# A change to a kernel

A Trainium2 kernel in Tile for eight cores. Each change is traced through the code before it is run; then its result is given, and at the end why.

## The inputs

From the reference program:

~~~python
D_MODEL = 1024
BATCH = 1
SEQ = 512
DEPTH = 1
DEC_BATCH = 1
DEC_SEQ = 2048
PAST_LEN = 128
N_MEM = 256
BRANCH_W = 512
N_BRANCH = 3
EPS = 1e-6
GLA_HEADS = 4
GLA_DK = 64
GLA_DV = 128
GLA_RANK = 16
GLA_TAU = 16.0
GLA_CHUNK = 64
GLA_Q = GLA_HEADS * GLA_DK
GLA_V = GLA_HEADS * GLA_DV
DIFF_HEADS = 4
DIFF_HD = 64
DIFF_DV = 2 * DIFF_HD
DIFF_QK = DIFF_HEADS * 2 * DIFF_HD
DIFF_V = DIFF_HEADS * DIFF_DV
Q_BLOCK = 128
CROSS_HEADS = 4
CROSS_HD = 128
CROSS_Q = CROSS_HEADS * CROSS_HD
SPLITS = (GLA_Q, GLA_Q, GLA_V, 2 * GLA_RANK, BRANCH_W,
          DIFF_QK, DIFF_QK, DIFF_V, BRANCH_W,
          CROSS_Q, BRANCH_W, N_BRANCH * D_MODEL)
IN_COLS = GLA_Q * 2 + GLA_V + 2 * GLA_RANK + BRANCH_W + DIFF_QK * 2 + DIFF_V + BRANCH_W + CROSS_Q + BRANCH_W + N_BRANCH * D_MODEL
kernel_name = "hybrid_gla_diffattn_memxattn_encoder"
_drawn_inputs = setup_float32
def setup_float32(seed: int = 0) -> dict:
    key = jax.random.key(0)
    ks = jax.random.split(key, 17)
    f32 = jnp.float32
    nrm = lambda k, s: jax.random.normal(k, s, f32)
    return {
        "x_prompt": nrm(ks[0], (BATCH, SEQ, D_MODEL)),
        "x_sample": nrm(ks[1], (DEC_BATCH, DEC_SEQ, D_MODEL)),
        "mem_prompt": nrm(ks[2], (BATCH, N_MEM, D_MODEL)),
        "mem_sample": nrm(ks[3], (DEC_BATCH, N_MEM, D_MODEL)),
        "norm_g": 1.0 + 0.02 * nrm(ks[4], (DEPTH, D_MODEL)),
        "w_in": nrm(ks[5], (DEPTH, D_MODEL, IN_COLS)) * D_MODEL ** -0.5,
        "gla_gate_w2": nrm(ks[6], (DEPTH, 2, GLA_RANK, GLA_Q)) * GLA_RANK ** -0.5,
        "gla_gate_b": 0.1 * nrm(ks[7], (DEPTH, 2, GLA_Q)),
        "gla_norm_g": 1.0 + 0.02 * nrm(ks[8], (DEPTH, GLA_DV)),
        "diff_lambda": 0.1 * nrm(ks[9], (DEPTH, 4, DIFF_HD)),
        "diff_norm_g": 1.0 + 0.02 * nrm(ks[10], (DEPTH, DIFF_DV)),
        "mem_norm_g": 1.0 + 0.02 * nrm(ks[11], (DEPTH, D_MODEL)),
        "w_mem_kv": nrm(ks[12], (DEPTH, D_MODEL, 2 * CROSS_Q)) * D_MODEL ** -0.5,
        "w_branch": nrm(ks[13], (DEPTH, N_BRANCH, BRANCH_W, D_MODEL)) * BRANCH_W ** -0.5,
        "w_out": nrm(ks[14], (DEPTH, D_MODEL, D_MODEL)) * D_MODEL ** -0.5,
        "final_norm_g": 1.0 + 0.02 * nrm(ks[15], (D_MODEL,)),
    }
def setup_float32(seed=0):
    import zlib
    import numpy as np
    out = dict(_drawn_inputs(seed))
    spreads = {}
    factors = {'norm_g': 3.57,
     'gla_gate_b': 4.502,
     'gla_norm_g': 8.0,
     'diff_lambda': 8.0,
     'diff_norm_g': 8.0,
     'mem_norm_g': 8.0,
     'final_norm_g': 2.859}
    for name, (base, spread) in spreads.items():
        noise = np.random.default_rng([zlib.crc32(name.encode()), seed]).standard_normal(out[name].shape)
        drawn = base * np.exp(spread * noise) if base else spread * noise
        out[name] = __import__('jax').numpy.asarray(drawn.astype(out[name].dtype))
    for name, factor in factors.items():
        out[name] = (out[name] * factor).astype(out[name].dtype)
    return out
def setup_inputs():
    return {k: jnp.asarray(v).astype(jnp.bfloat16) for k, v in setup_float32(0).items()}
~~~

## The kernel

This version passes the check below. Parts that the changes do not touch are left out, as marked.

~~~python
import math
from collections import deque
from contextlib import ExitStack
from functools import partial
import ml_dtypes
import numpy as np
import concourse.bass as bass
import concourse.tile as tile
from concourse import mybir
F32 = mybir.dt.float32
BF16 = mybir.dt.bfloat16
FP16 = mybir.dt.float16
ALU = mybir.AluOpType
ACTF = mybir.ActivationFunctionType
AX = mybir.AxisListType
NCORE = 8
EPS = 1e-6
LAMBDA_INIT = 0.8 - 0.6 * math.exp(0.0)
OFF = dict(gq=0, gk=256, gv=512, glr=1024, za=1056, dq=1568, dk=2080, dv=2592,
           zb=3104, cq=3616, zc=4128, gate=4640)
TILES = [(0, 64), (64, 128), (192, 128)]
VW = 130
KW = 2560 + 320
AUG1 = 57
KR = (71, 128)
UNIT = 32.0
AROWS = 7
def input_shard_spec():
    ax = ("core_a", "core_b", "hbm")
    return {
        "x_prompt": (None, ax, None),
        "x_sample": (None, ax, None),
        "mem_prompt": (None, ax, None),
        "mem_sample": (None, ax, None),
    }
# ... lines 36 to 45 left out
        for ti in range(3):
# ... lines 47 to 55 left out
    at = np.zeros((NCORE, AROWS, KW), np.float32)
# ... lines 57 to 89 left out
def kernel(tc, ins, outs):
# ... lines 91 to 99 left out
    gd1 = nc.dram_tensor("gd1", [8, 128, 1280], FP16)
    gd4 = nc.dram_tensor("gd4", [8, 128, 3 * 520], FP16)
    gd2 = nc.dram_tensor("gd2", [8, 128, 256], FP16)
    gd5 = nc.dram_tensor("gd5", [8, 32, 1024], FP16)
    gys = nc.dram_tensor("gy", [8, 128, 1024], BF16)
    gd3 = nc.dram_tensor("gd3", [8, 128, 520], F32)
# ... lines 106 to 109 left out
    cc = ces.enter_context(tc.collective(replica_groups=groups, sems=6,
                                        shared_outs=[gd1[:], gd4[:], gd5[:], gd2[:], gd3[:], gys[:]]))
    csem = list(cc.sems)
    cp = es.enter_context(tc.tile_pool(name="const", bufs=1))
    wp = es.enter_context(tc.tile_pool(name="wts", bufs=6))
    pp = es.enter_context(tc.tile_pool(name="persist", bufs=1))
    sm = es.enter_context(tc.tile_pool(name="small", bufs=4))
    wk = es.enter_context(tc.tile_pool(name="work", bufs=2))
    ps = es.enter_context(tc.tile_pool(name="ps", bufs=3, space=bass.MemoryType.PSUM))
    def ptile(tag, bufs):
        def f(shape, dt=F32):
            return ps.tile(shape, dt, tag=tag, name=tag, bufs=bufs)
        return f
    pmm, pst, pmx = ptile("mm", 2), ptile("st", 3), ptile("mx", 2)
    psa = es.enter_context(tc.tile_pool(name="psa", bufs=1, space=bass.MemoryType.PSUM))
    accb = psa.tile([128, 3, VW], F32, name="accb")
    nacc = [0]
    def pacc(shape):
        k = nacc[0] % 3
        nacc[0] += 1
        return accb[:, k, :]
    mp = es.enter_context(tc.tile_pool(name="mem", bufs=1))
    def M(name, shape, dt, off):
        return mp.tile(shape, dt, name=name, tag=name, offset=off, bufs=1)
    A_KT = (0, 23040)
    A_VS, A_VP, A_ND, A_NDP, A_QA, L0 = 46080, 62720, 66880, 71232, 72256, 75328
    UZ0 = L0 + 43520
    mhalf = cp.tile([128, 4], F32, name="mhalf")
    nc.vector.memset(mhalf[:], -0.5)
    warm = cp.tile([128, 4], F32, name="warm")
    nc.scalar.activation(warm[:], mhalf[:], ACTF.Square)
    xt = M("xt", [128, 3, 1024], BF16, A_VS)
    memt = M("memt", [64, 1024], BF16, L0 + 25600)
    for t in (1, 2):
        nc.sync.dma_start(out=xt[:, t, :], in_=ins["x_sample"][0, (t - 1) * 128:t * 128, :])
    nc.sync.dma_start(out=xt[0:64, 0, :], in_=ins["x_prompt"][0])
    vec = cp.tile([22, 128], BF16, name="vec")
    nc.sync.dma_start(out=vec[0:8, :], in_=ins["norm_g"][0].rearrange("(k p) -> k p", p=128))
    nc.sync.dma_start(out=vec[8:16, :], in_=ins["mem_norm_g"][0].rearrange("(k p) -> k p", p=128))
    nc.sync.dma_start(out=vec[16:20, :], in_=ins["gla_gate_b"][0].rearrange("i (k p) -> (i k) p", p=128))
    nc.sync.dma_start(out=vec[20:21, :], in_=ins["gla_norm_g"][:, :])
    nc.sync.dma_start(out=vec[21:22, :], in_=ins["diff_norm_g"][:, :])
    w_in = ins["w_in"][0]
    class Wt:
        def __init__(self, src, ncol):
            self.b = []
            for c in range(0, ncol, 256):
                t = wp.tile([128, 8, 256], BF16, tag="w", name="w")
                nc.sync.dma_start(out=t[:], in_=src[:, c:c + 256].rearrange("(k p) c -> p k c", p=128))
                self.b.append(t)
        def col(self, k, c, m):
            return self.b[c // 256][:, k, c % 256:c % 256 + m]
    def w_at(nm, ncol=512, extra=0):
        return Wt(w_in[:, OFF[nm] + extra:OFF[nm] + extra + ncol], ncol)
    ch = cp.tile([128, chf_np.shape[1]], FP16, name="ch")
    nc.scalar.dma_start(out=ch[:], in_=chf_d[:])
    cb = cp.tile([128, cbf_np.shape[1]], BF16, name="cb")
    nc.scalar.dma_start(out=cb[:], in_=cbf_d[:])
    I = cb[:, 0:128]
    MFB = cb[:, 128:384].rearrange("p (d t) -> p d t", d=2)
    RESET = cb[:, 384:704]
    IH = ch[:, 0:128]
    D = ch[:, 128:256]
    QAC = ch[:, 256:640].rearrange("p (q c) -> p q c", q=3)
    wdk = w_at("dk")
    wdv = w_at("dv")
    def rstd_of(ssq, n, dim):
        k = ssq.shape[1]
        y = sm.tile([128, 4], F32, tag="rstd", name="rstd")
        nc.gpsimd.tensor_scalar(y[:n, 0:k], ssq, 1.0 / dim, EPS, ALU.mult, ALU.add)
        nc.gpsimd.tensor_tensor(y[:n, 0:k], y[:n, 0:k], mhalf[:n, 0:k], ALU.pow)
        return y
    hT = pp.tile([128, 8, 320], FP16, name="hT")
    mT = M("memT", [128, 8, 64], FP16, L0 + 15872)
    def norm_h(src, n):
        junk = wk.tile([128, 1024], BF16, tag="junk", name="junk", bufs=1)
        ssq = sm.tile([128, 1], F32, tag="ssq", name="ssq")
        nc.scalar.activation(junk[:n], src, ACTF.Square, accum_out=ssq[:n])
        r = rstd_of(ssq[:n], n, 1024)
        h = M("hm", [128, 1024], FP16, L0 + 23552)
        nc.vector.tensor_scalar(h[:n], src, r[:n, 0:1], None, ALU.mult)
        return h
    def norm_t(h, n, gcol, dst):
        tp = pst([128, 8, 128], FP16)
        for k in range(8):
            nc.tensor.transpose(tp[:, k, 0:n], h[:n, k * 128:(k + 1) * 128], IH[:n, :n])
        nc.vector.tensor_tensor(dst, tp[:, :, 0:n],
                                gv32[:, gcol:gcol + 8].unsqueeze(2).broadcast_to([128, 8, n]), ALU.mult)
    ssx = sm.tile([128, 3], F32, name="ssx", bufs=1)
    nc.vector.memset(ssx[64:128, 0:1], 1024.0)
    for ti in (1, 0):
        n = TILES[ti][1]
        jk0 = wk.tile([128, 1024], BF16, tag="junk", name="junk", bufs=1)
# ... lines 203 to 207 left out
    nc.gpsimd.dma_start(out=memt[32:64, :], in_=ins["mem_prompt"][0])
    wlr = M("wlr", [128, 8, 32], BF16, L0 + 11776)
    nc.gpsimd.dma_start(out=wlr[:], in_=w_in[:, OFF["glr"]:OFF["glr"] + 32].rearrange("(k p) c -> p k c", p=128))
    w2z = M("w2z", [32, 2, 256], BF16, L0 + 12288)
    nc.gpsimd.memset(w2z[:], 0.0)
    for i in range(2):
        nc.gpsimd.dma_start(out=w2z[16 * i:16 * i + 16, i, :], in_=ins["gla_gate_w2"][0, i])
    pidp = nc.gpsimd.partition_id()
    rt = cp.tile([128, 24], F32, name="rt")
    nc.gpsimd.dma_start(out=rt[:], in_=rt_d[bass.ds(pidp, 1), :].broadcast_to([128, 24]))
    lp = M("lp", [128, 256], BF16, L0 + 13312)
    nc.gpsimd.dma_start(out=lp[:], in_=ins["diff_lambda"][:, :, :].rearrange("o a b -> o (a b)").broadcast_to([128, 256]))
    gfin = cp.tile([128, 1024], BF16, name="gfin")
    nc.gpsimd.dma_start(out=gfin[:], in_=ins["final_norm_g"][:].unsqueeze(0).broadcast_to([128, 1024]))
    hxs = []
    for ti, (c0, n) in enumerate(TILES):
        h = M(f"hx{ti}", [128, 1024], FP16, 2048 * ti)
        hxs.append(h)
    for ti in (1, 2, 0):
# ... lines 227 to 230 left out
    gv32 = cp.tile([128, 22], F32, name="gv32")
    nc.vector.tensor_copy(gv32[:], vps[:])
    gsc = cp.tile([128, 3], F32, name="gsc")
# ... lines 234 to 236 left out
    for k0 in range(0, 8, 2):
        tp = pst([128, 2, 320], FP16)
        for k in range(2):
            for ti in (1, 2, 0):
                c0, n = TILES[ti]
                nc.tensor.transpose(tp[:, k, c0:c0 + n], hxs[ti][:n, (k0 + k) * 128:(k0 + k + 1) * 128], IH[:n, :n])
        nc.vector.tensor_scalar(hT[:, k0, :], tp[:, 0, :], gv32[:, k0:k0 + 1], None, ALU.mult)
        nc.scalar.mul(hT[:, k0 + 1, :], tp[:, 1, :], gv32[:, k0 + 1:k0 + 2])
    nd = M("nd", [128, 2176], FP16, A_ND)
    ndp = M("ndp", [64, 512], FP16, A_NDP)
    nc.gpsimd.dma_start(out=nd[:], in_=tz_d[:, bass.ds(2048 - 128 - pidp * 256, 2176)])
    nc.gpsimd.dma_start(out=ndp[:], in_=tz_d[0:64, bass.ds(2048 - pidp * 64, 512)])
    QA = M("qa", [128, 4, 3, 128], FP16, A_QA)
# ... lines 250 to 256 left out
        nc.gpsimd.dma_start(out=Kt[i][p0:p0 + AROWS].rearrange("p a c -> p (a c)"),
                            in_=at_d[bass.ds(pidp, 1), :, :].rearrange("o r c -> (o r) c"))
    def proj_fm(wt, c, m=128, ps_=None):
        p = (ps_ or pst)([128, 320])
        for k in range(8):
            nc.tensor.matmul(p[:m, :], lhsT=wt.col(k, c, m), rhs=hT[:, k, :], start=k == 0, stop=k == 7)
        return p
    def proj_tm(wt, c0, n):
        p = pst([128, 512])
        for u in range(2):
            for k in range(8):
                nc.tensor.matmul(p[:n, 256 * u:256 * u + 256], lhsT=hT[:, k, c0:c0 + n], rhs=wt.b[u][:, k, :],
                                 start=k == 0, stop=k == 7)
        return p
    def gather(dst, src):
        sem = csem.pop()
        inc = cc.remote_dma_broadcast_einops(dst[:], src, remote_sem=sem, repeat="R p c -> S R p c")
        cc.wait_inc(sem, inc, acquire=[dst[:]])
    G1 = pp.tile([128, 1280 + 3 * 520], FP16, name="G1")
    G1k = G1[:, 0:1280].rearrange("p (h t) -> p h t", h=4)
    G1v = G1[:, 1280:].rearrange("p (t h c) -> p t h c", t=3, h=4)
    nc.vector.memset(G1[:, 1280:], 1.0)
    for h in range(4):
        p = proj_fm(wdk, h * 128)
        nc.scalar.copy(G1k[:, h, :], p[:])
    gather(gd1, G1[:, 0:1280])
    for ti, (c0, n) in enumerate(TILES):
        p = proj_tm(wdv, c0, n)
        nc.vector.tensor_copy(G1v[:n, ti, :, 0:128], p[:n].rearrange("p (h c) -> p h c", h=4))
    gather(gd4, G1[:, 1280:])
    for i in range(2):
        nc.gpsimd.tensor_copy(Kt[i][64 * i:64 * i + 64, :, 2560:2880], G1k[64 * i:64 * i + 64])
    hmem = norm_h(memt[:], 64)
    wdq = w_at("dq")
    Qt = [pp.tile([128, 4, 320], FP16, name=f"qt{i}") for i in range(2)]
    for h in range(4):
        p = proj_fm(wdq, h * 128)
        s = 0.125 * 4.0 ** (h + 1) / UNIT
        nc.scalar.mul(Qt[0][0:64, h, :], p[0:64, :], s)
        nc.vector.tensor_scalar(Qt[1][64:128, h, :], p[64:128, :], s, None, ALU.mult)
    gvT = M("gvT", [128, 3, 512], BF16, L0)
    nc.gpsimd.memset(gvT[64:128, 0, :], 0.0)
    p = pst([128, 320])
    for k in range(8):
        nc.tensor.matmul(p[:32, :], lhsT=wlr[:, k, :], rhs=hT[:, k, :], start=k == 0, stop=k == 7)
    glrT = M("glrT", [32, 320], BF16, L0 + 14336)
    nc.scalar.copy(glrT[:], p[:32, :])
    gqk = w_at("gq")
    gqT = M("gqT", [128, 2, 320], BF16, L0 + 20992)
    gkT = M("gkT", [128, 2, 320], BF16, L0 + 22272)
    p = proj_fm(gqk, 0)
    nc.scalar.mul(gqT[:, 0, :], p[:], 0.125)
    ab = M("ab", [128, 4, 320], F32, UZ0)
    mn = M("mn", [128, 4, 320], F32, UZ0 + 5120)
    for c in range(4):
        i, hp = c // 2, c % 2
        p = pmx([128, 320])
        nc.tensor.matmul(p[:], lhsT=w2z[:, i, hp * 128:(hp + 1) * 128], rhs=glrT[:], start=True, stop=True)
        b = gv32[:, 16 + c:17 + c]
        nc.scalar.activation(ab[:, c, :], p[:], ACTF.Abs, bias=b)
        nc.vector.tensor_scalar(mn[:, c, :], p[:], b, 0.0, ALU.add, ALU.min)
    abf = ab[:].rearrange("p c t -> p (c t)")
    nc.scalar.activation(abf, abf, ACTF.Exp, scale=-1.0)
    nc.scalar.activation(abf, abf, ACTF.Ln, bias=1.0)
    nc.vector.tensor_tensor(mn[:, 0:2], mn[:, 0:2], ab[:, 0:2], ALU.subtract)
    nc.gpsimd.tensor_tensor(mn[:, 2:4], mn[:, 2:4], ab[:, 2:4], ALU.subtract)
    Bc = M("Bc", [128, 4, 320], F32, UZ0 + 10240)
    for c in (2, 3, 0, 1):
        nc.vector.tensor_tensor_scan(Bc[:, c, :], RESET, mn[:, c, :], 0.0, ALU.mult, ALU.add)
    tot = cp.tile([128, 4, 5], F32, name="tot")
    B4 = Bc[:].rearrange("p c (b t) -> p c b t", t=64)
    nc.vector.tensor_copy(tot[:], B4[:, :, :, 63])
    tot20 = tot[:].rearrange("p c b -> p (c b)")
    def blk(t, i):
        return t[:, 2 * i:2 * i + 2, :].rearrange("p c (b t) -> p (c b) t", t=64)
    def bcast(t):
        return t.unsqueeze(2).broadcast_to([128, 10, 64])
    mid = cp.tile([128, 20], F32, name="mid")
    nc.gpsimd.tensor_tensor(mn[:, 2:4], mn[:, 2:4], Bc[:, 2:4], ALU.subtract)
    nc.gpsimd.tensor_tensor(blk(mn, 0), bcast(tot20[:, 0:10]), blk(Bc, 0), ALU.subtract)
    nc.vector.tensor_copy(mid[:, 0:10], blk(Bc, 0)[:, :, 31])
    nc.vector.tensor_copy(mid[:, 10:20], blk(mn, 1)[:, :, 32])
    nc.vector.tensor_tensor(blk(ab, 0), blk(Bc, 0), bcast(mid[:, 0:10]), ALU.subtract)
    nc.vector.tensor_tensor(blk(ab, 1), blk(mn, 1), bcast(mid[:, 10:20]), ALU.subtract)
    nc.vector.tensor_scalar(abf, abf, 640.0, -640.0, ALU.min, ALU.max)
    nc.gpsimd.tensor_tensor(blk(Bc, 1), blk(mn, 1), bcast(tot20[:, 10:20]), ALU.add)
    p = proj_fm(gqk, 128)
    nc.scalar.mul(gqT[:, 1, :], p[:], 0.125)
    for hp in range(2):
        p = proj_fm(gqk, 256 + hp * 128)
        nc.scalar.copy(gkT[:, hp, :], p[:])
    norm_t(hmem, 64, 8, mT[:])
    R16 = 1.0 / 16.0
    prods = {}
    for nm, srcq, parts, eng in (
            ("ks", gkT, [(mn, 0, R16), (mn, 1, -R16)], nc.vector),
            ("kd", gkT, [(ab, None, -R16)], nc.gpsimd),
            ("qd", gqT, [(ab, None, R16)], nc.gpsimd),
            ("qi", gqT, [(Bc, None, R16)], nc.gpsimd)):
        o = M(nm, [128, 2, 2, 320], BF16, {"ks": UZ0 + 15360, "kd": L0 + 32768, "qd": L0 + 39424, "qi": L0 + 3072}[nm])
        for src, i, sc in parts:
            if i is None:
                nc.scalar.activation(o[:].rearrange("p a b t -> p (a b t)"), src[:].rearrange("p c t -> p (c t)"),
                                     ACTF.Exp, scale=sc)
            else:
                nc.scalar.activation(o[:, i], src[:, 2 * i:2 * i + 2], ACTF.Exp, scale=sc)
        for i in range(2):
            eng.tensor_tensor(o[:, i], o[:, i], srcq[:], ALU.mult)
        prods[nm] = o
    qd, kd, ks, qi = prods["qd"], prods["kd"], prods["ks"], prods["qi"]
    Dt = cp.tile([128, 4, 5], F32, name="Dt")
    nc.scalar.activation(Dt[:], tot[:], ACTF.Exp, scale=R16)
    wcache = {"gv": w_at("gv")}
    for h in range(4):
        for i in range(2):
            q = slice(64 * i, 64 * i + 64)
            nc.sync.dma_start(out=Kt[i][q, h, 512:2560].rearrange("p (r t) -> p r t", r=8), in_=gd1k[q, h, :, 64:320])
    wcache["mk"] = Wt(ins["w_mem_kv"][0][:, 0:512], 512)
    wcache["mv"] = Wt(ins["w_mem_kv"][0][:, 512:1024], 512)
    lpr = M("lpr", [128, 2, 64], F32, L0 + 13824)
    lp4 = lp[:].rearrange("p (a b c) -> p a b c", a=2, b=2)
    nc.vector.tensor_tensor(lpr[:], lp4[:, :, 0, :], lp4[:, :, 1, :], ALU.mult)
    ls = cp.tile([128, 2], F32, name="ls")
    nc.vector.tensor_reduce(ls[:], lpr[:], axis=AX.X, op=ALU.add)
    le = cp.tile([128, 2], F32, name="le")
    nc.scalar.activation(le[:], ls[:], ACTF.Exp)
    lam = cp.tile([128, 1], F32, name="lam")
    nc.vector.scalar_tensor_tensor(lam[:], le[:, 0:1], LAMBDA_INIT, le[:, 1:2], ALU.add, ALU.subtract)
    nlam = cp.tile([128, 1], F32, name="nlam")
    nc.vector.tensor_scalar(nlam[:], lam[:], -1.0, None, ALU.mult)
    Vs = M("vs", [128, 8, 2, 4 * VW], FP16, A_VS)
    Vp = M("vp", [128, 4, 4 * VW], FP16, A_VP)
    def load_vs():
        nc.sync.dma_start(out=Vs[:].rearrange("p r t c -> p r (t c)"), in_=gd4[:, :, 520:1560].rearrange("r p c -> p r c"))
    def load_p():
        nc.gpsimd.tensor_scalar(gfin[:], gfin[:], 32.0, None, ALU.mult)
        for i in range(2):
            for h in range(4):
                q = slice(64 * i, 64 * i + 64)
                nc.sync.dma_start(out=Kt[i][q, h, 0:512].rearrange("p (r t) -> p r t", r=8), in_=gd1k[q, h, :, 0:64])
        for u in range(2):
            nc.sync.dma_start(out=Vp[64 * u:64 * u + 64],
                              in_=gd4[:, 0:64, 0:520].rearrange("(t u) p c -> u p t c", u=2)[u])
    fill = deque()
    def pump(k=1):
        for _ in range(k):
            if fill:
                fill.popleft()()
    cqT = M("cqT", [128, 4, 320], FP16, L0 + 36864)
    uz = M("uz", [128, 12, 320], BF16, UZ0)
    tg = M("tg", [128, 24, 320], BF16, UZ0 + 7680)
    oT = uz
    mode = {"ps": pst}
    def wget(nm, extra=0):
        if (nm, extra) not in wcache:
            wcache[nm, extra] = w_at(nm, 256, extra)
        return wcache[nm, extra]
    def f_cq(h):
        p = proj_fm(wget("cq", 256 * (h // 2)), 128 * (h % 2), ps_=mode["ps"])
        nc.scalar.mul(cqT[:, h, :], p[:], 128.0 ** -0.5)
    def f_z(br, w):
        p = proj_fm(wget(("za", "zb", "zc")[br], 256 * (w // 2)), 128 * (w % 2), ps_=mode["ps"])
        th = wk.tile([128, 320], BF16, tag="th", name="th")
        nc.scalar.activation(th[:], p[:], ACTF.Tanh, scale=0.5)
        nc.vector.scalar_tensor_tensor(uz[:, br * 4 + w, :], th[:], 1.0, p[:], ALU.add, ALU.mult)
    def f_gate(c):
        p = proj_fm(wget("gate", 256 * (c // 2)), 128 * (c % 2), ps_=mode["ps"])
        nc.scalar.activation(tg[:, c, :], p[:], ACTF.Tanh, scale=0.5)
    mk = M("mk", [128, 8, 4, 64], FP16, L0 + 39424)
    mv = M("mv", [128, 2, 2, 512], FP16, L0 + 32768)
    def f_memload():
        nc.gpsimd.dma_start(out=mk[:].rearrange("p r h t -> p r (h t)"),
                            in_=gd2[:].rearrange("r p c -> p r c"))
        for s in range(2):
            for u in range(2):
                nc.gpsimd.dma_start(out=mv[:, s, u, :], in_=gd5[4 * u:4 * u + 4, :, 512 * s:512 * s + 512].rearrange(
                    "r p c -> (r p) c"))
    def f_gv(ti):
        c0, n = TILES[ti]
        p = proj_tm(wcache["gv"], c0, n)
        nc.scalar.copy(gvT[:n, ti, :], p[:n])
    G2 = M("G2", [128, 256], FP16, L0 + 16896)
    G5 = M("G5", [32, 2, 512], FP16, L0 + 17408)
    def f_mk(u):
        for h in (2 * u, 2 * u + 1):
            p = pst([128, 64])
            for k in range(8):
                nc.tensor.matmul(p[:], lhsT=wcache["mk"].col(k, h * 128, 128), rhs=mT[:, k, :], start=k == 0, stop=k == 7)
            nc.scalar.copy(G2[:, h * 64:(h + 1) * 64], p[:])
        if u == 1:
            gather(gd2, G2[:])
    def f_mv():
        p = pst([128, 512])
        for u in range(2):
            for k in range(8):
                nc.tensor.matmul(p[:64, 256 * u:256 * u + 256], lhsT=mT[:, k, :], rhs=wcache["mv"].b[u][:, k, :], start=k == 0,
                                 stop=k == 7)
        for s in range(2):
            nc.scalar.copy(G5[:, s, :], p[32 * s:32 * s + 32, :])
        gather(gd5, G5[:].rearrange("p s c -> p (s c)"))
    def gating(br, ti, o):
        c0, n = TILES[ti]
        tp = pmm([128, 4, 128], BF16)
        for w in range(4):
            nc.tensor.transpose(tp[:, w, 0:n], o[:n, w * 128:(w + 1) * 128], I[:n, :n])
        nc.vector.scalar_tensor_tensor(oT[:, br * 4:br * 4 + 4, c0:c0 + n], tp[:, :, 0:n], gsc[:, br:br + 1],
                                       uz[:, br * 4:br * 4 + 4, c0:c0 + n], ALU.mult, ALU.mult)
    def normed(o, n, name):
        ssq = sm.tile([128, 4], F32, tag="ssq4", name="ssq4")
        sq = wk.tile([128, 1024], BF16, tag="junk", name="junk", bufs=1)
        for h in range(4):
            nc.scalar.activation(sq[:n, h * 128:(h + 1) * 128], o[:n, h, :], ACTF.Square, accum_out=ssq[:n, h:h + 1])
        r = rstd_of(ssq[:n], n, 128)
        ob = wk.tile([128, 512], BF16, tag="ob", name="ob", bufs=3)
        nc.gpsimd.tensor_tensor(ob[:n].rearrange("p (h c) -> p h c", h=4), o[:n],
                                r[:n, 0:4].unsqueeze(2).broadcast_to([n, 4, 128]), ALU.mult)
        return ob
    ksT = M("ksT", [128, 3, 4, 128], BF16, UZ0 + 10240)
    def f_kst(ti):
        c0, n = TILES[ti]
        tp = pmm([128, 4, 128], BF16)
        for c in range(4):
            nc.tensor.transpose(tp[:n, c, :], ks[:, c // 2, c % 2, c0:c0 + n], I)
        nc.scalar.copy(ksT[:n, ti], tp[:n])
    BLK = [(0, 0), (1, 0), (1, 64), (2, 0), (2, 64)]
    Sx = M("Sx", [128, 1040], BF16, L0 + 29184)
    Sxs = Sx[:, 0:1024].rearrange("p (s i h v) -> p s i h v", s=2, i=2, h=2)
    def u_block(b):
        ti, po = BLK[b]
        u = pmx([128, 2, 2, 128])
        for i in range(2):
            for hp in range(2):
                for e in range(2):
                    nc.tensor.matmul(u[64 * e:64 * e + 64, i, hp, :],
                                     lhsT=ksT[po:po + 64, ti, i * 2 + hp, 64 * e:64 * e + 64],
                                     rhs=gvT[po:po + 64, ti, (2 * hp + e) * 128:(2 * hp + e + 1) * 128],
                                     start=True, stop=True)
        return u
    Us = M("Us", [128, 4, 2, 2, 128], BF16, L0 + 20992)
    Sf = M("Sf", [128, 5, 2, 2, 128], BF16, L0 + 15872)
    def f_u(b):
        u = u_block(b)
        nc.scalar.copy(Sxs[:, 1] if b == 0 else Us[:, b - 1], u[:])
    def f_state():
        nc.gpsimd.tensor_copy(Sf[:, 2, 0], Us[:, 0, 0])
        nc.gpsimd.tensor_copy(Sf[:, 3, 1], Us[:, 3, 1])
        for i in range(2):
            order = [1, 2, 3, 4] if i == 0 else [4, 3, 2, 1]
            prev = Us[:, order[0] - 1, i]
            for step in range(1, 4):
                b = order[step]
                nxt = Sxs[:, 0, i] if step == 3 else Sf[:, order[step + 1], i]
                for hp in range(2):
                    nc.vector.scalar_tensor_tensor(nxt[:, hp, :], prev[:, hp, :], Dt[:, 2 * i + hp, b:b + 1],
                                                   Us[:, b - 1, i, hp, :], ALU.mult, ALU.add)
                prev = nxt
        tsum = Sx[:, 1024:1040].bitcast(F32).rearrange("p (s c) -> p s c", s=2)
        nc.vector.tensor_reduce(tsum[:, 0, :], tot[:, :, 1:5], axis=AX.X, op=ALU.add)
        nc.vector.tensor_copy(tsum[:, 1, :], tot[:, :, 0])
        gather(gd3, Sx[:].bitcast(F32))
    att = {}
    def f_att(ti, e):
        c0, n = TILES[ti]
        a = pmx([128, 2, 2, 128])
        r0 = 64 * e
        for i in range(2):
            for hp in range(2):
                nc.tensor.matmul(a[:n, i, hp, 0:n], lhsT=kd[r0:r0 + 64, i, hp, c0:c0 + n],
                                 rhs=qd[r0:r0 + 64, i, hp, c0:c0 + n], start=True, stop=True)
        s = M(f"att{ti}{e}", [128, 2, 2, 128], BF16, L0 + 5632 + 1024 * (2 * ti + e))
        if n < 128:
            nc.gpsimd.memset(s[n:128], 0.0)
        for i in range(2):
            nc.vector.tensor_tensor(s[:n, i, :, 0:n], a[:n, i, :, 0:n],
                                    MFB[:n, i, 0:n].unsqueeze(1).broadcast_to([n, 2, n]), ALU.mult)
        att[ti, e] = s
    Sc = M("Sc", [128, 2, 2, 2, 128], F32, L0 + 11776)
    cbx = {}
    def f_weights():
        Tall = cp.tile([128, 8, 8], F32, name="Tall")
        nc.gpsimd.dma_start(out=Tall[:], in_=gd3[:, :, 512:520].rearrange("r p c -> p r c"))
        T8 = Tall[:]
        W8 = cbx["W8"] = cp.tile([128, 2, 2, 2, 8], F32, name="W8")
        bt = cp.tile([128, 2, 2, 2, 8], F32, name="bt")
# ... lines 541 to 556 left out
        dpre = cbx["dpre"] = cp.tile([128, 4, 5], F32, name="dpre")
# ... lines 558 to 563 left out
    def f_sg(s, i):
        Sgt = mp.tile([128, 1024], F32, name="Sg", tag=f"Sg{i}", offset=L0 + 20992 + 4096 * i, bufs=1)
        cbx["Sg", s, i] = Sgt[:].bitcast(BF16).rearrange("p (r c) -> p r c", r=8)
        q0 = (s * 2 + i) * 128
        nc.gpsimd.dma_start(out=Sgt[:].rearrange("p (r c) -> p r c", r=8), in_=gd3[:, :, q0:q0 + 128].rearrange("r p c -> p r c"))
    def f_comb(s, i):
        Sg, W8 = cbx["Sg", s, i], cbx["W8"]
        tt = mp.tile([128, 7, 2, 128], BF16, name="tt", tag="tt", offset=L0 + 29184, bufs=1)
        t7 = tt[:]
        nc.gpsimd.tensor_tensor(t7, Sg[:, i:i + 7].rearrange("p r (h c) -> p r h c", h=2),
                                W8[:, s, i, :, i:i + 7].rearrange("p h r -> p r h").unsqueeze(3).broadcast_to([128, 7, 2, 128]),
                                ALU.mult)
        nc.gpsimd.tensor_tensor(t7[:, 0:3], t7[:, 0:3], t7[:, 3:6], ALU.add)
        nc.gpsimd.tensor_tensor(t7[:, 0], t7[:, 0], t7[:, 1], ALU.add)
        nc.gpsimd.tensor_tensor(t7[:, 2], t7[:, 2], t7[:, 6], ALU.add)
        nc.gpsimd.tensor_tensor(Sc[:, s, i], t7[:, 0], t7[:, 2], ALU.add)
    def f_sf(b):
        s = 1 if b == 0 else 0
        for i in range(2):
            if b == 0 or (i, b) in ((0, 1), (1, 4)):
                nc.gpsimd.tensor_copy(Sf[:, b, i], Sc[:, s, i])
            else:
                for hp in range(2):
                    nc.vector.scalar_tensor_tensor(Sf[:, b, i, hp, :], Sc[:, s, i, hp, :],
                                                   cbx["dpre"][:, 2 * i + hp, b:b + 1], Sf[:, b, i, hp, :], ALU.mult,
                                                   ALU.add)
    def gla_out(ti):
        c0, n = TILES[ti]
        og = wk.tile([128, 4, 128], F32, tag="od", name="og")
        for e in range(2):
# ... lines 594 to 596 left out
            for hp in range(2):
                h = 2 * hp + e
                for i in range(2):
# ... lines 600 to 602 left out
                    first = False
            for b, (bt_, po) in enumerate(BLK):
                if bt_ != ti:
                    continue
                for hp in range(2):
                    for i in range(2):
                        nc.tensor.matmul(o[po:po + 64, hp, :], lhsT=qi[r0:r0 + 64, i, hp, c0 + po:c0 + po + 64],
                                         rhs=Sf[r0:r0 + 64, b, i, hp, :], start=False,
                                         stop=(hp == 1 and i == 1), skip_group_check=True)
            nc.scalar.copy(og[:n].rearrange("p (hp e) c -> p hp e c", e=2)[:, :, e, :], o[:n])
        ob = normed(og, n, "gla")
        fill.insert(min(7, len(fill)), partial(gating, 0, ti, ob))
    def cross_steps(ti):
        c0, n = TILES[ti]
        s = 1 if ti == 0 else 0
        sums = sm.tile([128, 4], F32, tag="csum", name="csum")
        st_ = {}
        def scores(hp):
# ... lines 621 to 624 left out
            nm = sm.tile([128, 2], F32, tag="cmx", name="cmx")
            nc.vector.tensor_reduce(nm[:n], sp[:n], axis=AX.X, op=ALU.max, negate=True)
            pe = wk.tile([128, 4, 128], FP16, tag="cpe", name="cpe", bufs=2)
# ... lines 628 to 632 left out
        def tr(hp):
            tp = pmm([128, 4, 128], FP16)
            for q in range(4):
                nc.tensor.transpose(tp[:, q, 0:n], st_["pe", hp][:n, q, :], IH[:n, :n])
            pt = wk.tile([128, 4, 128], FP16, tag="cpt", name="cpt", bufs=2)
            nc.scalar.copy(pt[:, :, 0:n], tp[:, :, 0:n])
            st_["pt", hp] = pt
        def pv():
# ... lines 641 to 647 left out
            rec = sm.tile([128, 4], F32, tag="crec", name="crec")
            nc.vector.reciprocal(rec[:n], sums[:n])
            ob = wk.tile([128, 512], BF16, tag="ob", name="ob", bufs=3)
# ... lines 651 to 653 left out
        def both():
            scores(0)
            scores(1)
        return [both, partial(tr, 0), partial(tr, 1), pv, lambda: gating(2, ti, st_["ob"])]
    def max_steps(ti, h):
        c0, n = TILES[ti]
        nch = 1 if ti == 0 else 4
        mx = sm.tile([128, 2, 4], F32, tag="mx", name="mx")
        def pair(ch):
# ... lines 663 to 667 left out
            for i in range(2):
                nds = ndp[:] if ti == 0 else nd[:, 128 * (2 - ti) + 512 * ch:128 * (2 - ti) + 512 * ch + 512]
                jk = wk.tile([128, 512], FP16, tag="jk", name="jk", bufs=1)
# ... lines 671 to 675 left out
        def final():
            tp = pmm([128, 128], FP16)
            nc.tensor.transpose(tp[:, 0:n], QA[:n, h, ti, :], IH[:n, :n])
            nc.vector.tensor_copy(Qt[0][64:64 + AROWS, h, c0:c0 + n], tp[64:64 + AROWS, 0:n])
            nc.vector.tensor_copy(Qt[1][0:64, h, c0:c0 + n], tp[0:64, 0:n])
        return [partial(pair, ch) for ch in range(nch)], final
    def unit_jobs(ti, h, od, acc_box):
        c0, n = TILES[ti]
        if ti == 0:
            tiles = [(128 * t, 128, Vp[:, t, h * VW:(h + 1) * VW]) for t in range(4)]
        else:
            tiles = [(512 + 128 * t, 128, Vs[:, t // 2, t % 2, h * VW:(h + 1) * VW]) for t in range(16)]
        own = (2560 + c0, n, G1v[:n, ti, h, :])
        grp = [tiles[b:b + 4] for b in range(0, len(tiles), 4)]
# ... lines 690 to 693 left out
        def score(bi):
            job = jobs[bi]
            st = pst([128, 4, 128])
            m = job[0][1][1]
            for t, (i, (col, m, _)) in enumerate(job):
                nc.tensor.matmul(st[:m, t, 0:n], lhsT=Kt[i][0:KR[i], h, col:col + m], rhs=Qt[i][0:KR[i], h, c0:c0 + n],
                                 start=True, stop=bi < last)
# ... lines 701 to 703 left out
            pt = wk.tile([128, 4, 128], FP16, tag="pt", name="pt", bufs=4)
            nc.scalar.activation(pt[:m, 0:k, 0:n], st[:m, 0:k, 0:n], ACTF.Exp, scale=UNIT * 4.0 ** -(h + 1))
            pts[bi] = pt
        def value(bi):
# ... lines 708 to 710 left out
            acc, pt, k = acc_box[0], pts[bi], len(job)
            for t, (i, (_, m, v)) in enumerate(job):
                nc.tensor.matmul(acc[i][:n, :], lhsT=pt[:m, t, 0:n], rhs=v, start=bi == 0 and t == 0,
                                 stop=bi == len(jobs) - 1 and t == k - 1, skip_group_check=True)
            if bi < len(jobs) - 1:
                return
            r2 = sm.tile([128, 2], F32, tag="r2", name="r2")
            nc.vector.reciprocal(r2[:n, 0:1], acc[0][:n, 128:129])
            t1 = wk.tile([128, 128], F32, tag="t1", name="t1", bufs=1)
# ... lines 720 to 722 left out
            nc.vector.scalar_tensor_tensor(od[:n, h, :], acc[1][:n, 0:128], r2[:n, 1:2], t1[:n], ALU.mult, ALU.add)
        return [(partial(score, b), partial(value, b)) for b in range(len(jobs))]
    mgT = hT
    wbr = [M(f"wbr{br}", [128, 4, 1024], BF16, L0 + 8192 * br) for br in range(3)]
    wo = [M(f"wo{u}", [128, 8, 512], BF16, L0 + 24576 + 8192 * u) for u in range(2)]
    xrs = {}
    def load_xr(ti):
        n = TILES[ti][1]
        xrs[ti] = xr = wp.tile([128, 1024], BF16, tag="w", name="xr")
        nc.sync.dma_start(out=xr[:n], in_=ins["x_prompt"][0] if ti == 0 else ins["x_sample"][0, (ti - 1) * 128:ti * 128, :])
    def load_wbr():
        for br in range(3):
            nc.sync.dma_start(out=wbr[br][:], in_=ins["w_branch"][0, br].rearrange("(k p) c -> p k c", p=128))
    def load_wo():
        for u in range(2):
            nc.sync.dma_start(out=wo[u][:], in_=ins["w_out"][0][:, u * 512:(u + 1) * 512].rearrange(
                "(k p) c -> p k c", p=128))
        load_xr(1)
    def open_out(name, n, off):
        st = ExitStack()
        ya = M(name, [n, 8, 1024], BF16, off)
        return ya, st.enter_context(tc.collective(replica_groups=groups, sems=1, shared_outs=[ya[:]])), st
    us = {}
    ybox = {}
    def branch(ti, d0, nd_, br, ps_, last):
        c0, n = TILES[ti]
        p = ps_([128, nd_, n])
        for d in range(nd_):
            dt = d0 + d
            for w in range(4):
                nc.tensor.matmul(p[:, d, :], lhsT=wbr[br][:, w, dt * 128:(dt + 1) * 128],
                                 rhs=oT[:, br * 4 + w, c0:c0 + n], start=w == 0, stop=w == 3)
        tgs = tg[:, br * 8 + d0:br * 8 + d0 + nd_, c0:c0 + n]
        dst = mgT[:, d0:d0 + nd_, c0:c0 + n]
        if br == 0:
            nc.vector.scalar_tensor_tensor(dst, tgs, 1.0, p[:], ALU.add, ALU.mult)
            return
        ut = wk.tile([128, 512], BF16, tag="us", name="us", bufs=2)
# ... lines 761 to 763 left out
    def finish(ti, ps_):
        c0, n = TILES[ti]
        xf = wp.tile([128, 1024], F32, tag="w", name="xf")
        xg = wp.tile([128, 512], F32, tag="w", name="xg")
        xr = xrs[ti]
        ssq = sm.tile([128, 2], F32, tag="ssqf", name="ssqf")
        def half_(half):
            p = ps_([128, 512])
            for dt in range(8):
                nc.tensor.matmul(p[:n], lhsT=mgT[:, dt, c0:c0 + n], rhs=wo[half][:, dt, :], start=dt == 0, stop=dt == 7)
            sl = slice(half * 512, half * 512 + 512)
            nc.vector.scalar_tensor_tensor(xf[:n, sl], p[:n], 0.5, xr[:n, sl], ALU.mult, ALU.add)
            if half == 1:
                nc.gpsimd.tensor_tensor(xg[:n], xf[:n, sl], gfin[:n, sl], ALU.mult)
            junk = wk.tile([128, 1024], BF16, tag="junk", name="junk", bufs=1)
            nc.scalar.activation(junk[:n, sl], xf[:n, sl], ACTF.Square, accum_out=ssq[:n, half:half + 1])
        def send():
            hi = slice(512, 1024)
            r = sm.tile([128, 1], F32, tag="rfin", name="rfin")
            nc.gpsimd.tensor_scalar(r[:n], ssq[:n, 0:1], ssq[:n, 1:2], 1024.0 * EPS, ALU.add, ALU.add)
            nc.gpsimd.tensor_tensor(r[:n], r[:n], mhalf[:n, 0:1], ALU.pow)
            y = wp.tile([128, 1024], BF16, tag="w", name="y")
            nc.scalar.mul(y[:n, hi], xg[:n], r[:n, 0:1])
            nc.vector.scalar_tensor_tensor(y[:n, 0:512], xf[:n, 0:512], r[:n, 0:1], gfin[:n, 0:512], ALU.mult, ALU.mult)
            if ti == 1:
                gather(gys, y[:])
                nc.sync.dma_start(out=outs[1][0].rearrange("(r t p) d -> t r p d", r=8, t=2)[0], in_=gys[:])
                return
            ya, cc2, _ = ybox[ti]
            sem = cc2.sems[0]
            inc = cc2.remote_dma_broadcast_einops(ya[:], y[:n], remote_sem=sem, repeat="R p c -> S p R c")
            cc2.wait_inc(sem, inc, acquire=[ya[:]])
            if ti == 2:
                dst = outs[1][0].rearrange("(r t p) d -> t p r d", r=8, t=2)[1]
            else:
                dst = outs[0][0].rearrange("(r p) d -> p r d", r=8)
            nc.sync.dma_start(out=dst, in_=ya[:])
        return [partial(half_, 0), partial(half_, 1), send]
    units = [(ti, h) for ti in (1, 2, 0) for h in range(4)]
    mq = deque()
    pend = []
    for ti, h in units:
        pairs, fin = max_steps(ti, h)
        mq.extend(pairs[:2])
        mq.extend(pend)
        mq.extend(pairs[2:])
        pend = [fin]
    mq.extend([lambda: None] + pend)
    jobs = []
    ods = {}
    for ti, h in units:
        if h == 0:
            ods[ti] = wk.tile([128, 4, 128], F32, tag="od", name="od")
        sv = unit_jobs(ti, h, ods[ti], [None])
        jobs.extend([(ti, h, b, len(sv)) + x for b, x in enumerate(sv)])
    fill.extend([partial(f_gv, t) for t in range(3)] + [partial(f_mk, 0), partial(f_mk, 1), f_mv])
    light = deque([partial(f_kst, t) for t in range(3)] + [partial(f_u, b) for b in range(5)] + [f_state]
                  + [partial(f_att, t, e) for t in range(3) for e in range(2)])
    heavy = deque([partial(f_cq, h) for h in range(4)] + [partial(f_z, br, w) for br in (2, 0, 1) for w in range(4)])
    while light or heavy:
        if heavy:
            fill.append(heavy.popleft())
        if light:
            fill.append(light.popleft())
    mode["ps"] = pmm
    fill.insert(9, load_vs)
    pump(7)
    for _ in range(7):
        mq.popleft()()
        pump(2)
    chain = deque()
    for ti in (1, 2, 0):
        chain.extend(cross_steps(ti))
    combs = deque([f_weights] + [partial(f, q, i) for q in range(2) for f in (f_sg, f_comb) for i in range(2)]
                  + [partial(f_sf, b) for b in (1, 2, 3, 4, 0)])
    glas = deque(partial(gla_out, t) for t in (1, 2, 0))
    gates = deque(partial(f_gate, br * 8 + d0 + d) for d0 in (0, 2) for br in range(3) for d in range(2))
    for _ in range(4):
        fill.append(gates.popleft())
    fill.extend([f_memload, gates.popleft(), gates.popleft(), load_p])
    while chain or gates or combs:
        if chain:
            fill.append(chain.popleft())
        if gates:
            fill.append(gates.popleft())
        if combs:
            fill.append(combs.popleft())
    for f in glas:
        fill.append(f)
        fill.append(lambda: None)
    debt = pdebt = 0.0
    jobs[0][4]()
    jobs[1][4]()
    njob = {t: sum(j[0] == t for j in jobs) for t in range(3)}
    rate = 1.03 * len(fill) / njob[1]
    for g, (ti, h, b, nb, sc, val) in enumerate(jobs):
        debt += 0.74
        while mq and debt >= 1:
            mq.popleft()()
            debt -= 1
        if ti == 2 and (h, b) == (0, 0):
            g2 = [partial(f_gate, br * 8 + d0 + d) for d0 in (4, 6) for br in range(3) for d in range(2)]
            fill.extend(g2[:6] + [load_wbr] + g2[6:] + [load_wo])
            for d0 in (0, 4):
                fill.extend(partial(branch, 1, d0, 4, br, pmm, br == 2) for br in range(3))
            fill.append(lambda: fill.extendleft(finish(1, pmm)[::-1]))
            fill.extend(partial(branch, 2, d0, 4, br, pmm, False) for br in (0, 2) for d0 in (0, 4))
            fill.extend(partial(branch, 0, 0, 8, br, pmm, False) for br in (0, 2))
            fill.extend([partial(load_xr, 2), partial(load_xr, 0)])
            rate = 1.1 * len(fill) / njob[2]
        if ti == 0 and (h, b) == (0, 0):
            rate = 0.5
        pdebt += rate
        while fill and pdebt >= 1:
            pump()
            pdebt -= 1
        if g + 2 < len(jobs):
            jobs[g + 2][4]()
        val()
        if b == nb - 1 and h == 3:
            ob = normed(ods[ti], TILES[ti][1], "diff")
            if ti == 1:
                fill.insert(min(8, len(fill)), partial(gating, 1, ti, ob))
            elif ti == 2:
                obs = ob
                late = [partial(gating, 1, 2, obs), partial(branch, 2, 0, 4, 1, pmm, True), partial(branch, 2, 4, 4, 1, pmm, True)]
    while fill:
        pump()
    for f in late:
        f()
    fin = finish(2, pst)
    fin[0]()
    fin[1]()
    gating(1, 0, ob)
    ces.close()
    ybox[2] = open_out("yb", 128, A_VS)
    fin[2]()
    for d0 in (0, 4):
        branch(0, d0, 4, 1, pst, True)
    ybox[2][2].close()
    ybox[0] = open_out("yp", 64, A_KT[0])
    for f in finish(0, pst):
        f()
    ybox[0][2].close()
    es.close()
~~~

## The check

Each version is built for the chip and then run in the instruction-level simulator with its race detector on. The run must end, and the outputs must be finite and agree with the reference within bounds. A version can fail by a data race, a semaphore race, a deadlock, NaN or inf, wrong values, a read of memory that it has not written, or a refusal by the build. The simulator fills memory that was never written with NaN and refuses most reads of bytes that still belong to an earlier tile. Tile gives a tile its slot at its first write; tiles of one tag take their slots in the order in which the code first writes them, while other ready work may be reordered; a deadlock over slots is found when the kernel is built. The race detector takes semaphore waits and drains, with what follows from them, as order. Queue order serves between TensorE's matmuls and transposes, except in the row-tile case below; on another engine it does not order a compute instruction's write after an earlier compute instruction's read, whatever the distance. It also counts as data races, when nothing orders them, two engines on one PSUM bank and 32-partition quadrant, reads included; two matmuls from different row tiles of one tiling mode into one bank and quadrant; and two Pool instructions in which different Q7 cores both read or both write the same 16 partitions, the cores being counted from each operand's start partition. A wait on an engine's compute instruction covers its earlier compute instructions. Most reads of SBUF or PSUM bytes last written under another tensor's name are refused, padding included.

## Change 1, to the kernel above

~~~diff
--- before.py
+++ after.py
@@ -294,6 +294,7 @@
         s = 0.125 * 4.0 ** (h + 1) / UNIT
         nc.scalar.mul(Qt[0][0:64, h, :], p[0:64, :], s)
         nc.vector.tensor_scalar(Qt[1][64:128, h, :], p[64:128, :], s, None, ALU.mult)
+    norm_t(hmem, 64, 8, mT[:])
     gvT = M("gvT", [128, 3, 512], BF16, L0)
     nc.gpsimd.memset(gvT[64:128, 0, :], 0.0)
     p = pst([128, 320])
@@ -345,7 +346,6 @@
     for hp in range(2):
         p = proj_fm(gqk, 256 + hp * 128)
         nc.scalar.copy(gkT[:, hp, :], p[:])
-    norm_t(hmem, 64, 8, mT[:])
     R16 = 1.0 / 16.0
     prods = {}
     for nm, srcq, parts, eng in (
@@ -386,8 +386,9 @@
     nc.vector.tensor_scalar(nlam[:], lam[:], -1.0, None, ALU.mult)
     Vs = M("vs", [128, 8, 2, 4 * VW], FP16, A_VS)
     Vp = M("vp", [128, 4, 4 * VW], FP16, A_VP)
-    def load_vs():
-        nc.sync.dma_start(out=Vs[:].rearrange("p r t c -> p r (t c)"), in_=gd4[:, :, 520:1560].rearrange("r p c -> p r c"))
+    def load_vs(q):
+        nc.sync.dma_start(out=Vs[:, 2 * q:2 * q + 2].rearrange("p r t c -> p r (t c)"),
+                          in_=gd4[2 * q:2 * q + 2, :, 520:1560].rearrange("r p c -> p r c"))
     def load_p():
         nc.gpsimd.tensor_scalar(gfin[:], gfin[:], 32.0, None, ALU.mult)
         for i in range(2):
@@ -403,8 +404,8 @@
             if fill:
                 fill.popleft()()
     cqT = M("cqT", [128, 4, 320], FP16, L0 + 36864)
-    uz = M("uz", [128, 12, 320], BF16, UZ0)
-    tg = M("tg", [128, 24, 320], BF16, UZ0 + 7680)
+    uz = M("uz", [128, 12, 320], BF16, UZ0 + 15360)
+    tg = M("tg", [128, 24, 320], BF16, UZ0)
     oT = uz
     mode = {"ps": pst}
     def wget(nm, extra=0):
@@ -471,7 +472,7 @@
         nc.gpsimd.tensor_tensor(ob[:n].rearrange("p (h c) -> p h c", h=4), o[:n],
                                 r[:n, 0:4].unsqueeze(2).broadcast_to([n, 4, 128]), ALU.mult)
         return ob
-    ksT = M("ksT", [128, 3, 4, 128], BF16, UZ0 + 10240)
+    ksT = M("ksT", [128, 3, 4, 128], BF16, UZ0 + 20480)
     def f_kst(ti):
         c0, n = TILES[ti]
         tp = pmm([128, 4, 128], BF16)
@@ -819,14 +820,16 @@
     fill.extend([partial(f_gv, t) for t in range(3)] + [partial(f_mk, 0), partial(f_mk, 1), f_mv])
     light = deque([partial(f_kst, t) for t in range(3)] + [partial(f_u, b) for b in range(5)] + [f_state]
                   + [partial(f_att, t, e) for t in range(3) for e in range(2)])
-    heavy = deque([partial(f_cq, h) for h in range(4)] + [partial(f_z, br, w) for br in (2, 0, 1) for w in range(4)])
+    heavy = deque([partial(f_cq, h) for h in range(4)] + [partial(f_gate, br * 8 + d0 + d) for d0 in (0, 2) for br in range(3)
+                                                   for d in range(2)])
     while light or heavy:
         if heavy:
             fill.append(heavy.popleft())
         if light:
             fill.append(light.popleft())
     mode["ps"] = pmm
-    fill.insert(9, load_vs)
+    for q in range(4):
+        fill.insert(9 + 5 * q, partial(load_vs, q))
     pump(7)
     for _ in range(7):
         mq.popleft()()
@@ -837,7 +840,7 @@
     combs = deque([f_weights] + [partial(f, q, i) for q in range(2) for f in (f_sg, f_comb) for i in range(2)]
                   + [partial(f_sf, b) for b in (1, 2, 3, 4, 0)])
     glas = deque(partial(gla_out, t) for t in (1, 2, 0))
-    gates = deque(partial(f_gate, br * 8 + d0 + d) for d0 in (0, 2) for br in range(3) for d in range(2))
+    gates = deque(partial(f_z, br, w) for br in (2, 0, 1) for w in range(4))
     for _ in range(4):
         fill.append(gates.popleft())
     fill.extend([f_memload, gates.popleft(), gates.popleft(), load_p])
@@ -857,10 +860,6 @@
     njob = {t: sum(j[0] == t for j in jobs) for t in range(3)}
     rate = 1.03 * len(fill) / njob[1]
     for g, (ti, h, b, nb, sc, val) in enumerate(jobs):
-        debt += 0.74
-        while mq and debt >= 1:
-            mq.popleft()()
-            debt -= 1
         if ti == 2 and (h, b) == (0, 0):
             g2 = [partial(f_gate, br * 8 + d0 + d) for d0 in (4, 6) for br in range(3) for d in range(2)]
             fill.extend(g2[:6] + [load_wbr] + g2[6:] + [load_wo])
@@ -880,6 +879,10 @@
         if g + 2 < len(jobs):
             jobs[g + 2][4]()
         val()
+        debt += 0.74
+        while mq and debt >= 1:
+            mq.popleft()()
+            debt -= 1
         if b == nb - 1 and h == 3:
             ob = normed(ods[ti], TILES[ti][1], "diff")
             if ti == 1:
~~~

### Trace

1. The hunks in order.
- `norm_t(hmem, 64, 8, mT[:])` moves from after the gkT loop to after the Qt loop. It touches one `st` PSUM tile, `hm`, `gv32` and `memT`.
- `load_vs` becomes `load_vs(q)`, which writes two r-slots of `Vs` from `gd4`.
- `uz` moves to UZ0+15360 and `tg` to UZ0.
- `ksT` moves to UZ0+20480.
- `heavy` takes the 12 early gates instead of the 12 `f_z`.
- Four `load_vs` entries go to fill indices 9, 14, 19 and 24.
- `gates` now holds the `f_z` calls.
- The `mq` pump moves from the head of the job loop to after `val()`.

2. Moved `norm_t`. Are its inputs written?
- `hmem = norm_h(memt[:], 64)` stands before `wdq`, and `gv32` is filled earlier.
- `memT` covers L0+15872..16896. `hm` is L0+23552..25600, `gkT` ends at L0+23552, and `glrT` ends at L0+14976.
- `Sf` starts at L0+15872 and `Us` covers L0+20992..25088. Both are first written inside `fill`, as before.
- The `st` tile is 8*128*2 = 2048 bytes, one bank. The transpose is FP16 to FP16, and the evacuation is a VectorE instruction with one PSUM tensor input, which the Trainium skill's PSUM page allows.
- TensorE now waits sooner for `hmem`, whose rstd runs on Pool behind the two gathers. Those gathers send only `G1`, produced earlier on every core, so there is no cycle.

3. `load_vs(q)` shapes. The destination `Vs[:, 2q:2q+2]` becomes [128, 2, 1040]. The source `gd4[2q:2q+2, :, 520:1560]` becomes [128, 2, 1040]. For q = 0 the slots are 0..1 and for q = 3 they are 6..7, so all eight are covered without overlap. `gd4` was acquired by `gather(gd4, ...)`. `xt` (A_VS..A_VS+6144) was last needed by the input norm.

4. Is every `Vs` slot loaded before a value matmul reads it?
- Fill holds 6 + 16 + 15 = 37 entries, then 41 with the loads. Indices 9, 14, 19 and 24 exist.
- `pump(7)` plus 7 times `pump(2)` pops indices 0..20, so q = 0, 1, 2 are issued before the job loop. Index 24 is not.
- The remaining length is 20 + 4 gates + 4 (memload, two, load_p) + 15 chain + 6 gates + 14 combs + 6 glas = 69.
- Jobs per unit: 16 tiles times two i, plus two own entries, make 34, and `st` holds 4, so at least 9. With njob[1] = 36, rate = 1.03*69/36 = 1.97.
- Iteration 0 pumps one (21), iteration 1 two (22, 23), iteration 2 two (24, 25). The pump precedes `val()`, so q = 3 is written in program order before value 2.
- Slots 6..7 are tiles 12..15, `grp[3]`. The job list is partly left out. With groups in order, the earliest reader is job 3 at the soonest (one i first). So the load is earlier.

5. Layout of `uz`, `tg`, `ksT`.
- `tg` is 24*320*2 = 15360 bytes, UZ0..15360. That is exactly `ab` (0..5120), `mn` (5120..10240) and `Bc` (10240..15360).
- `uz` is 7680 bytes, 15360..23040. `ks` is 15360..17920. `ksT` is 3072 bytes, 20480..23552.

6. Does `tg` overwrite live gate logs? `mn`, `ab` and `Bc` are last read by the Exp activations in the `prods` loop, and `Dt` reads `tot`, a copy. All stand before any pump. `f_gate` first runs as the fifth heavy entry, so Tile orders its write after those reads.

7. Does `uz` overwrite `ks` or `ksT` while they are needed? `f_kst` (light 0..2) reads `ks` and `f_u` (light 3..7) reads `ksT`. All light entries lie within the first 41 of fill. Every `f_z` is appended after them, and fill is popped from the left. The write of `uz` therefore follows, and `uz` can wait for the releases without a cycle. `ksT` and `ks` do not meet (17920 < 20480). `mk` ends at L0+43520 = UZ0, so it does not reach `tg`.

8. Space. The last byte of `mem` grows from UZ0+23040 to UZ0+23552, 512 bytes. The printed pools already add to about 216,000 bytes (mem 141,888 + weights 24,576 + persist 15,936 + work 26,368 + const 6,560 + small). That exceeds the 212,992 of a 208 KiB budget, which therefore cannot be the limit the passing version met. Against the 229,376 active bytes, roughly 12,000 remain. Some lines are left out, so this may not be exact.

9. Are `uz` and `tg` filled before use?
- The first four `gates` entries are `f_z(2, 0..3)`. The next two are br 0, w 0..1, and six follow one per loop round: br 0 w 2..3, then br 1.
- `gating(2, 1)` is the fifth chain entry, after the br 2 entries. `gating(0, ...)` is inserted only when `gla_out` runs, near the end of fill. `gating(1, ...)` comes after the unit of h = 3.
- `branch` reads all 24 `tg` columns: d0 in 0, 2 come from `heavy`, and 4, 6 from `g2`, ahead of `branch`. Each 256-column weight block is used by two consecutive calls, so the six `w` slots turn over as they should.

10. The moved `mq` pump. Does a score read `Qt` rows before `final` writes them?
- Unit 0 has 4 entries. Later sample units have two pairs, the previous `final`, then two pairs. `final` of unit u, up to unit 6, is entry 7+5u: 7, 12, 17.
- Seven are popped before the loop, so unit 0 is ready for `jobs[0]` and `jobs[1]`.
- Unit 1's first score is job 9, issued at g = 7. Seven earlier iterations add 7*0.74 = 5.18, so 5 pops and 12 in all: just enough. More jobs per unit would only relax this.
- Unit 2 (job 18, g = 16): 11.84, 18 popped against 17. Unit 7 (job 63, g = 61): all 49 are popped, 41 being needed. Prompt units have theirs long before.

11. Prompt pairs (entry 40 onward) need `load_p`, which is fill entry 28 of the 69 and pumps near iteration 14. Entry 40 needs 33 loop pops, near iteration 44. The lines inside `pair` are left out, but their order after `load_p` is kept.

12. Weighing. The tightest accesses are the score of job 9, covered by the twelfth `mq` entry with no margin, and value reads of `Vs` slots 6..7, covered by the load pumped in iteration 2 before `val()`. The `uz` write over `ks`/`ksT` is closed by the fill order. No fault is met on the printed lines, so the forecast is a pass. The residual doubt is the job list and the other lines left out.

Verdict before the run: it passes the check (chance of passing: 88 in 100).

### Result

The version was refused by the build.

~~~text
ValueError: Not enough space for pool "mem" with 139.0625 kb per partition, max_allocated=0 in MemoryType.SB. There was 138.84375 kb per partition left
Pool allocated at kernel.py:148
~~~

## Trying a fix

The message says that pool `mem` wants 139.0625 kb per partition while 138.84375 kb is left: 142,400 bytes against 142,176, an excess of 224. UZ0 is 75328 + 43520 = 118848. The highest printed `mem` tile is `ksT`, 3 * 4 * 128 * 2 = 3072 bytes at UZ0 + 20480, so it ends at 142,400, the refused size. `uz` ends 512 bytes lower, at 141,888, which is the top that `tg` gave before. The moved `ksT` line alone set this off. A repair must keep `ksT` below UZ0 + 23040, clear of `tg`, written from UZ0 while `ksT` is in use, and of `ks`, its source, at UZ0 + 15360 to 17920. UZ0 + 17920 supplies both and ends at UZ0 + 20992, inside the later `uz`. No other printed offset passes the old top.

~~~diff
--- before.py
+++ after.py
@@ -473,5 +473,5 @@
                                 r[:n, 0:4].unsqueeze(2).broadcast_to([n, 4, 128]), ALU.mult)
         return ob
-    ksT = M("ksT", [128, 3, 4, 128], BF16, UZ0 + 20480)
+    ksT = M("ksT", [128, 3, 4, 128], BF16, UZ0 + 17920)
     def f_kst(ti):
         c0, n = TILES[ti]
~~~

The pool top returns to 141,888 bytes, 138.5625 kb, under the 138.84375 kb left. `ksT` starts where `ks` ends and lies wholly under `uz`, whose first write follows every `f_u` in `fill`, so no new order over slots arises. What the refusal may have hidden is the later pump: the score of job 9 has exactly its twelfth `mq` entry, and the last `Vs` load comes in iteration 2. Both rest on a left-out job list, a modest risk. Chance of passing: 88 in 100.

The patched version passed the check.

The run confirms that `ksT` at `UZ0 + 17920` fits and that the check passes; it was not run on a chip. The patch cures the fault and gives up no part of the change. One word of the try is too strong: a repair "must keep `ksT` below UZ0 + 23040". The pool may reach 142,176 bytes, which is UZ0 + 23328. No hunk was tested alone, so none is proven by itself.

## Why change 1 failed

The fault is plain space. A pool of fixed offsets is as large as the furthest end among its tiles, and it must fit what the other pools leave. The message states the second half, and the size it names is exactly the end of the moved `ksT`, which bears out the first. The Trainium skill's SBUF page gives the room behind it, about 208 KiB usable on trn2. Before the change the old end of `tg` left 288 bytes to spare, while `ksT` at `UZ0 + 10240` ended well inside the pool. The growth of 512 bytes used up that margin.

On a chip. The build refuses this version, so no program exists and nothing reaches a chip.

The trace in hindsight. Step 8 went wrong. It found the 512-byte growth, then discarded the correct limit because "The printed pools already add to about 216,000 bytes". Its "work 26,368" is 4096 too high. The printed tags add to 22,272: junk 2048, th 1280, ob 3072, od 4096, jk 1024, pt 4096, cpe 2048, cpt 2048, t1 512, us 2048. The likely slip is counting `og` apart, although it is written with `tag="od"`.

With that figure corrected, and small at 1312 after padding to 32 bytes, the printed pools total 212,544 before the change. That is about 300 below the budget of about 212,800 (about 208 KiB), and 512 more exceeds it by about 200. The message agrees: the 142,176 left and the 70,656 of the other printed pools add to 212,832, about 208 KiB. The "roughly 12,000 remain" rested on taking all 229,376 active bytes as available, against the 16 KiB scratch carveout that the SBUF page subtracts.

To carry over. When a change raises the furthest end of a fixed-offset pool, add every pool in padded bytes, counting each shared tag once, against the 208 KiB of the SBUF page. If the passing kernel seems to exceed that, recheck the sum before discarding the limit.
